# A change to a kernel

A Trainium2 kernel in raw Bass. Each change is traced through the code before it is run; then its result is given, and at the end why.

## The inputs

From the reference program:

~~~python
D_MODEL = 1024
BATCH = 1
SEQ = 256
DEPTH = 2
CHUNK = 64
Q_BLOCK = 128
PLE_DIM = 256
D_FF = 2816
CONV_DIM = 512
CONV_GROUPS = 8
CONV_K = 3
N_HEADS = 8
NOPE_DIM = 128
ROPE_DIM = 64
V_DIM = 128
Q_LORA = 384
KV_LORA = 256
ROPE_THETA = 10000.0
EPS = 1e-6
QK_DIM = NOPE_DIM + ROPE_DIM
ATTN_SCALE = QK_DIM ** -0.5
IN_SPLITS = (CONV_DIM, CONV_DIM, CONV_DIM, Q_LORA, KV_LORA, ROPE_DIM, D_MODEL, D_MODEL)
IN_COLS = sum(IN_SPLITS)
GLA_HEADS = 4
GLA_DK = D_MODEL // 2 // GLA_HEADS
GLA_DV = D_MODEL // GLA_HEADS
GLA_GATE_RANK = 16
GLA_TAU = 16.0
GLA_CHUNK = 64
NSA_HEADS = 16
NSA_GROUPS = 4
NSA_HPG = NSA_HEADS // NSA_GROUPS
NSA_HEAD_DIM = D_MODEL // NSA_HEADS
CMP_BLOCK = 32
CMP_STRIDE = 16
CMP_HIDDEN = 256
SLC_BLOCK = 64
SLC_TOP_N = 16
WINDOW = 512
ROPE_THETA_2 = 500000.0
ROT_DIM = NSA_HEAD_DIM // 4
N_EXPERTS = 16
N_EXPERT_GROUPS = 4
EXPERTS_PER_GROUP = N_EXPERTS // N_EXPERT_GROUPS
TOP_K = 2
D_FF_EXPERT = D_MODEL // 4
DN_ALPHA = (2 * DEPTH) ** 0.25
def setup_inputs(seed=0):
    out = dict(first_inputs(seed))
    for name, value in second_inputs(seed + 1).items():
        if name != "x":
            out[name + "_2"] = value
    return out
def setup_inputs(seed=0):
    import zlib
    import numpy as np
    out = dict(_drawn_inputs(seed))
    spreads = {}
    factors = {'nsa_cmp_pe_2': 2.721}
    for name, (base, spread) in spreads.items():
        noise = np.random.default_rng([zlib.crc32(name.encode()), seed]).standard_normal(out[name].shape)
        drawn = base * np.exp(spread * noise) if base else spread * noise
        out[name] = __import__('jax').numpy.asarray(drawn.astype(out[name].dtype))
    for name, factor in factors.items():
        out[name] = (out[name] * factor).astype(out[name].dtype)
    return out
~~~

## The kernel

This version passes the check below. Parts that the changes do not touch are left out, as marked.

~~~python
import math
from contextlib import ExitStack, contextmanager
import numpy as np
import concourse.bass as bass
from concourse import mybir
F32 = mybir.dt.float32
F32R = mybir.dt.float32r
BF16 = mybir.dt.bfloat16
I32 = mybir.dt.int32
ALU = mybir.AluOpType
ACT = mybir.ActivationFunctionType
AX = mybir.AxisListType
P = 128
T = 256
TT = T // P
D = 1024
KD = D // P
DEPTH = 2
DFF = 2816
CONV = 512
QL, KVL, ROPE, NOPE, VD, NH = 384, 256, 64, 128, 128, 8
QKD = NOPE + ROPE
SCALE = QKD ** -0.5
CHUNK = 64
EPS, LN_EPS = 1e-6, 1e-5
GH, GDK, GDV, GRANK, GTAU = 4, 128, 256, 16, 16.0
NHEADS, NG, HPG, DH = 16, 4, 4, 64
# ... lines 28 to 31 left out
NE, EG = 16, 4
# ... lines 33 to 56 left out
MASK_COLS = 2 * 3 * P
LAYER_SMALL = dict(ffn1=8, mix=8, qn=3, kvn=2, conv=12, ffn2=8, ple=8)
# ... lines 59 to 78 left out
LAYER_AT, _ = offsets(LAYER_SMALL)
# ... lines 80 to 117 left out
    seen = end[None, None, :] <= pos[:, :, None]
# ... lines 119 to 147 left out
def weight_stream(a):
# ... lines 149 to 180 left out
    q, k, v, _, r = np.split(w, np.cumsum([nk, nk, nv, GRANK]), axis=1)
# ... lines 182 to 185 left out
    q, kc, vc, ks, vs, kw, vw, _ = np.split(w, np.cumsum([NHEADS * DH] + [n] * 6), axis=1)
# ... lines 187 to 228 left out
class Seen:
    def __init__(self, who, per_trip):
        self.who, self.per_trip, self.count, self.loops = who, per_trip, {}, []
    def more(self, sem, n=1, tag=""):
        key = sem.name + tag
        self.count[key] = self.count.get(key, 0) + n
        return self.at(sem, tag)
    def at(self, sem, tag=""):
# ... lines 237 to 244 left out
    def loop(self, engine, label, trips):
        before = dict(self.count)
# ... lines 247 to 254 left out
def two_blocks(nc, per_trip, stream, consts, masks, smalls, x_in, p_in, pos_in, out):
    n_units = stream.shape[0]
    with ExitStack() as ctx:
        def sb(name, shape, dt=F32):
            return ctx.enter_context(nc.sbuf_tensor(name, shape, dt))
        def sem(name):
            return ctx.enter_context(nc.semaphore(name))
# ... lines 262 to 276 left out
        mask_bf = sb("mask_bf", [P, MASK_COLS], BF16)
        ident_bf = sb("ident_bf", [P, P], BF16)
        zero = sb("zero", [P, 512], BF16)
        stats = sb("stats", [P, 64])
# ... lines 281 to 283 left out
        y_hi = nc.alloc_sbuf_tensor_at("y_hi", [P, KD, T], F32R, offset=y_at)
        y_lo = nc.alloc_sbuf_tensor_at("y_lo", [P, KD, T], F32R, offset=y_at + 4 * KD * T)
        raw_y = nc.alloc_sbuf_tensor_at("raw_y", [P, 2, UNIT], F32, offset=y_at)
        slots_x = nc.alloc_sbuf_tensor_at("slots_x", [P, BLOCKS, 2, KD, P], F32R, offset=arena_at)
        psa = ctx.enter_context(nc.psum_tensor("psa", [P, 4, 512], F32))
        psd = ctx.enter_context(nc.psum_tensor("psd", [P, 4, 512], F32))
# ... lines 290 to 295 left out
        def view(at, *shape):
            n = math.prod(shape)
            v = arena[:, at:at + n]
            if len(shape) == 1:
                return v
            names = "abcd"[:len(shape)]
            return v.rearrange(f"p ({' '.join(names)}) -> p {' '.join(names)}",
                               **{c: s for c, s in zip(names, shape)})
# ... lines 304 to 312 left out
        ident, ones = const("ident"), const("ones")
# ... lines 314 to 336 left out
        probs1 = view(14860, 3, 384)
# ... lines 338 to 342 left out
        probs_t1 = [t[:].rearrange("p a t -> p (a t)")[:, 0:384] for t in (side, act_gate)]
# ... lines 344 to 382 left out
        parts_bn = stats[:, 0:48].rearrange("p (a j s) -> p a j s", a=TT, s=6)
        tok_mv = stats[:, 48:52].rearrange("p (a s) -> p a s", s=2)
        tok_rstd, tok_shift = stats[:, 52:54], stats[:, 54:56]
        rms_by_token = stats[:, 56:58]
        turn_psd = [psd_of(b) for b in range(4)]
        turn_rest = [psd_of(0), psd_of(1), psa_of(1), psa_of(3)]
        nsa_q = view(0, KD, T)
# ... lines 390 to 396 stand in the diff
        nsa_vc = view(14336, 2, 2, P)
        nsa_hid_rows = view(11264, 2, CHID)
        nsa_s = view(12288, TT, NHEADS, 16)
        nsa_p = view(12800, TT, NHEADS, 16)
        nsa_pt = view(11264, NG, T)
        nsa_probs = view(12288, 3, 384)
        nsa_probs_t = [view(13440 + 384 * i, 384) for i in range(2)]
        nsa_hid = view(15360, 4, 60)
        nsa_kcm = view(15600, 64)
        nsa_kct = view(15664, 64)
# ... lines 407 to 412 stand in the diff
        pool_ready = sem("pool_ready")
        raw_full = [sem(f"raw_full{s}") for s in range(SLOTS + 3)]
        raw_rest = [sem(f"raw_rest{s}") for s in range(SLOTS)]
        hi_done = sem("hi_done")
# ... lines 417 to 433 left out
        xh_ready = sem("xh_ready")
        x_ready = sem("x_ready")
        s_done = sem("s_done")
        nmax_ready = sem("nmax_ready")
        exp_done = sem("exp_done")
        p_ready = sem("p_ready")
        t_done = sem("t_done")
        pt_ready = sem("pt_ready")
        pv_done = sem("pv_done")
        o_done = sem("o_done")
# ... lines 444 to 446 left out
        pt_copied = sem("pt_copied")
        for_act = sem("for_act")
        for_pe = sem("for_pe")
        act_out = sem("act_out")
        pe_out = sem("pe_out")
        pe_to_act = sem("pe_to_act")
# ... lines 453 to 458 stand in the diff
        tok_rstd_ready = sem("tok_rstd_ready")
        shift_ready = sem("shift_ready")
        first_normal, second_normal = sem("first_normal"), sem("second_normal")
# ... lines 462 to 476 left out
        def pair(bank):
            return psa[:, bank, :].rearrange("p (a t) -> p a t", a=2)
# ... lines 479 to 487 left out
        def _(sp):
# ... lines 489 to 541 left out
        def _(pool):
# ... lines 543 to 551 left out
            pool.tensor_copy(ident_bf[:], ident).then_inc(pool_ready, 1)
# ... lines 553 to 555 left out
            for kind in range(2):
                pool.wait_ge(keys_copied, kind + 1)
                pool.tensor_tensor(x32[:, 2 * kind:2 * kind + 2, :], nsa_k32[:, kind],
                                   const("cosk").unsqueeze(1).broadcast_to([P, 2, T]),
                                   ALU.mult).then_inc(keys_by_cos, 1)
# ... lines 561 to 566 stand in the diff
            seen.more(unit_done, SLOTS, "result")
            ring = [0]
            def step(ins):
                ins.then_inc(act_step, 1)
                act.wait_ge(act_step, seen.more(act_step))
            moe_ring = []
            def split_hi():
                s = ring[0] % SLOTS
                ring[0] += 1
                if moe_ring:
# ... lines 577 to 579 left out
                    act.activation(w_hi[:, s, :], raws[r], ACT.Copy).then_inc(hi_done, 2)
# ... lines 581 to 583 left out
                act.activation(w_hi[:, s, UNIT_HALVES[0]], raw[:, s, UNIT_HALVES[0]], ACT.Copy).then_inc(hi_done, 1)
                act.wait_ge(raw_rest[s], seen.more(raw_rest[s], 16))
                act.activation(w_hi[:, s, UNIT_HALVES[1]], raw[:, s, UNIT_HALVES[1]], ACT.Copy).then_inc(hi_done, 1)
            def split_x(pieces, src, hi, to=0):
                for a, b in pieces:
                    act.wait_ge(x32_ready, seen.more(x32_ready))
                    act.activation(hi[:, to + a:to + b, :], src[:, a:b, :], ACT.Copy).then_inc(xh_ready, 1)
            def operand_piece(j, gains, hi):
# ... lines 592 to 594 left out
                ins.then_inc(xh_ready, 1)
# ... lines 596 to 609 left out
            def inverse_root(mean_square, features=D, eps=EPS):
# ... lines 611 to 613 left out
                act.activation(rstd[:], rstd[:], ACT.Exp, scale=-0.5).then_inc(rstd_ready, 1)
            def token_norm(i, z, banks, split=False):
# ... lines 616 to 618 left out
                act.activation(tok_rstd, tok_rstd, ACT.Exp, scale=-0.5).then_inc(tok_rstd_ready, 1)
                act.wait_ge(shift_ready, seen.more(shift_ready))
                for tt in range(TT):
                    ins = act.activation(normal(tt, 1), z(tt, 1), ACT.Identity, scale=tok_rstd[:, tt:tt + 1],
                                         bias=tok_shift[:, tt:tt + 1])
                ins.then_inc(second_normal, 1)
                def scale_and_shift(pair_of):
                    act.wait_ge(turned, seen.more(turned, 2))
                    for k in (2 * pair_of, 2 * pair_of + 1):
                        c = i * KD + k
                        ins = act.activation(h[:, k, :], banks[pair_of][:, (k % 2) * T:(k % 2) * T + T], ACT.Identity,
                                             scale=small("ln_g")[:, c:c + 1], bias=small("ln_b")[:, c:c + 1])
# ... lines 631 to 634 left out
                def high(j):
                    lo, hi = PIECES[j]
                    act.activation(x_hi[:, lo:hi, :], h[:, lo:hi, :], ACT.Copy).then_inc(xh_ready, 1)
# ... lines 638 to 653 left out
            def feed_forward(label, trips, hid_to=y_hi):
                def trip(first):
# ... lines 656 to 668 left out
                    act.activation(hid_to[:, 0:2, :], side[:], ACT.Copy).then_inc(hid_hi, 1)
# ... lines 670 to 674 left out
            def moe(last):
                def tokens_hi(half):
                    for tt in range(TT):
                        act.wait_ge(token_out, seen.more(token_out))
                        act.activation(token_h[:, tt, 512 * half:512 * half + 512], psa[:, 2 * half + tt, :],
                                       ACT.Copy).then_inc(token_hi, 1)
                def slots(k, part):
                    act.wait_ge(gathered, seen.more(gathered))
                    bs = gather_blocks[part]
                    act.activation(slots_x[:, bs, 0, k, :],
                                   gather_banks[(2 * k + part) % 6][:, 0:P * (bs.stop - bs.start)].rearrange(
                                       "p (b s) -> p b s", s=P), ACT.Copy).then_inc(slots_hi, 1)
# ... lines 687 to 690 left out
                def hidden_hi(n):
                    act.wait_ge(moe_turned, seen.more(moe_turned))
                    act.activation(hid_h[:, n % 2], psa[:, 2 + n % 2, 0:SIDE].rearrange("p (k s) -> p k s", k=2),
                                   ACT.Copy).then_inc(moe_hid_hi, 1)
                def out_hi(b):
                    for half in range(2):
# ... lines 697 to 700 left out
                        act.activation(y_h[:, b, 512 * half:512 * half + 512], psd[:, 2 * (b % 2) + half, :],
                                       ACT.Copy).then_inc(moe_out_hi, 1)
# ... lines 703 to 705 left out
                act.activation(logits_t[0:NE, :], psd[0:NE, 0, 0:T], ACT.Copy).then_inc(logits_copied, 1)
# ... lines 707 to 714 left out
                for n in range(TILES):
# ... lines 716 to 719 left out
                    if n == 0:
                        act.wait_ge(one_hot_turned, seen.more(one_hot_turned))
                        act.activation(one_hot_t[:, 0:2, :], psd[:, 2, :].rearrange("p (b t) -> p b t", b=2), ACT.Copy)
                        act.activation(one_hot_t[:, 2:4, :], psa[:, 2, :].rearrange("p (b t) -> p b t", b=2), ACT.Copy)
                        act.activation(one_hot_t[:, 4, :], psa[:, 3, 0:T], ACT.Copy).then_inc(one_hot_copied, 1)
                    if n >= EG and n % EG == 0:
                        out_hi(n // EG - 1)
                    if more or not last:
                        split_hi()
                    hidden_hi(n)
# ... lines 730 to 736 stand in the diff
                        act.wait_ge(nmax_ready, seen.more(nmax_ready))
                        b = 8 * (t % 4)
                        act.activation(probs[:, t % 3, 0:P], psa[:, t % 4, 0:P], ACT.Exp,
                                       bias=stats[:, b + 2:b + 3], scale=scale, accum_out=stats[:, b + 4:b + 5])
                        act.activation(probs[:, t % 3, P:384], psa[:, t % 4, P:384], ACT.Exp,
                                       bias=stats[:, b + 3:b + 4], scale=scale,
                                       accum_out=stats[:, b + 5:b + 6]).then_inc(exp_done, 1)
# ... lines 744 to 751 stand in the diff
            split_hi()
            split_hi()
            squares()
            with seen.loop(act, "layers", DEPTH) as l:
# ... lines 756 to 766 left out
                act.activation(cos1, trig_x[:, 1, :], ACT.Sin).then_inc(act_out, 1)
# ... lines 768 to 772 left out
                act.activation(rstd_low[:], rstd_low[:], ACT.Exp, scale=-0.5).then_inc(rstd_ready, 1)
                units(4)
                split_x([(0, 3)], q_c, y_hi, to=4)
                split_x([(0, 2)], kv_c, y_hi)
                units(4)
                act.wait_ge(for_act, seen.more(for_act))
                act.activation(g_conv, g_conv, ACT.Sigmoid).then_inc(act_out, 1)
                units(4)
                split_x([(0, 4)], conv_c, x_hi)
# ... lines 782 to 788 stand in the diff
                act.activation(x_hi[:, 6:8, :], p_all[:, bass.ds(l * 2, 2), :], ACT.Copy).then_inc(act_out, 1)
                feed_forward("ffn2", FF_TRIPS, x_hi)
                operand(gain("ple"), y_hi)
                units(2, lambda j: act.activation(g_mla[:, 4 * j:4 * j + 4, :], four(j), ACT.Copy).then_inc(gate_out, 1))
# ... lines 793 to 814 left out
            act.activation(gla_t, gla_t, ACT.Ln, bias=1.0).then_inc(act_out, 1)
# ... lines 816 to 819 left out
            act.activation(gla_kend, gla_t, ACT.Exp, scale=1.0 / GTAU).then_inc(act_out, 1)
# ... lines 821 to 825 left out
            for i in range(GH):
                act.wait_ge(pe_to_act, seen.more(pe_to_act))
                act.activation(sq8[:, 2 * i:2 * i + 2, :], pair(i), ACT.Square).then_inc(head_squared, 1)
            logs_and_powers()
            act.wait_ge(stat_done, seen.more(stat_done))
            step(act.activation(gla_rs, psd[:, 0:2, :].rearrange("p a (b t) -> p (a b) t", b=2), ACT.Ln,
                                bias=LN_EPS, scale=1.0 / GDV))
            act.activation(gla_rs, gla_rs, ACT.Exp, scale=-0.5).then_inc(rstd_ready, 1)
# ... lines 834 to 841 left out
            for a in range(2):
# ... lines 843 to 847 left out
                act.activation(by_block(y_hi, a)[:, :, 60:62], pe_both, ACT.Copy).then_inc(xh_ready, 1)
            units(2)
            act.wait_ge(pe_to_act, seen.more(pe_to_act))
            act.activation(nsa_gates, psa[:, 2, 0:96].rearrange("p (a c) -> p a c", a=2),
                           ACT.Sigmoid).then_inc(act_out, 1)
            units(2 + 2 + 1)
            act.wait_ge(for_act, seen.more(for_act))
            act.activation(nsa_hid, nsa_hid, ACT.Silu).then_inc(act_out, 1)
# ... lines 856 to 872 stand in the diff
            moe(last=True)
            token_norm(3, scattered, turn_rest)
        @block.vector
        def _(dve):
# ... lines 877 to 879 left out
            def step(ins):
                ins.then_inc(dve_step, 1)
                dve.wait_ge(dve_step, seen.more(dve_step))
            def mark(signal):
                dve.drain().then_inc(signal, 1)
            def settle():
                dve.drain()
            moe_ring = []
            def split_lo():
                s = ring[0] % SLOTS
                ring[0] += 1
                if moe_ring:
                    r = moe_ring.pop(0)
                    dve.wait_ge(hi_done, seen.more(hi_done, 2))
                    dve.tensor_tensor(w_lo[:, s, :], raws[r], w_hi[:, s, :], ALU.subtract).then_inc(lo_done, 2)
                    return
                for c in UNIT_HALVES:
                    dve.wait_ge(hi_done, seen.more(hi_done))
                    dve.tensor_tensor(w_lo[:, s, c], raw[:, s, c], w_hi[:, s, c], ALU.subtract).then_inc(lo_done, 1)
            def split_x(pieces, src, hi, lo, to=0):
                for a, b in pieces:
                    dve.wait_ge(xh_ready, seen.more(xh_ready))
                    dve.tensor_tensor(lo[:, to + a:to + b, :], src[:, a:b, :], hi[:, to + a:to + b, :],
                                      ALU.subtract).then_inc(x_ready, 1)
            def operand_lo(j, gains, to):
                dve.wait_ge(xh_ready, seen.more(xh_ready))
# ... lines 906 to 909 left out
                ins.then_inc(x_ready, 1)
            def fold_squares():
                dve.wait_ge(sq_ready, seen.more(sq_ready))
                step(dve.tensor_tensor(x32[:, 0:4, :], x32[:, 0:4, :], x32[:, 4:8, :], ALU.add))
                dve.tensor_tensor(x32[:, 0:2, :], x32[:, 0:2, :], x32[:, 2:4, :], ALU.add).then_inc(folded, 1)
# ... lines 915 to 959 left out
            def feed_forward(label, trips, hid=(y_hi, y_lo), after=None):
                def trip(first):
# ... lines 962 to 966 left out
                    times_rstd(act_gate[:], pair(0)).then_inc(gate_scaled, 1)
# ... lines 968 to 976 left out
                    dve.tensor_tensor(hid[1][:, 0:2, :], side[:], hid[0][:, 0:2, :],
                                      ALU.subtract).then_inc(hid_ready, 1)
# ... lines 979 to 983 left out
                for b in range(4):
# ... lines 985 to 990 left out
                    dve.scalar_tensor_tensor(hb, db, 0.5, hb, ALU.mult, ALU.add).then_inc(norm_in, 1)
                    if b > 0:
                        operand_lo(b - 1, *after)
# ... lines 994 to 1003 stand in the diff
                    if t < items:
                        b, s = 8 * (t % 4), t % 4
                        dve.wait_ge(s_done, seen.more(s_done))
                        dve.tensor_reduce(stats[:, b:b + 1], psa[:, s, 0:P], AX.X, ALU.max)
                        step(dve.tensor_reduce(stats[:, b + 1:b + 2], psa[:, s, P:384], AX.X, ALU.max))
                        dve.tensor_scalar(stats[:, b + 2:b + 4], stats[:, b:b + 2], -scale, None,
                                          ALU.mult).then_inc(nmax_ready, 1)
                    if 0 <= t - 1 < items:
                        u = t - 1
# ... lines 1013 to 1020 stand in the diff
                                          ALU.mult).then_inc(p_ready, 1)
            dve.memset(zero[:], 0.0).then_inc(for_pe, 1)
            dve.sem_inc(lo_done, 2 * SLOTS)
# ... lines 1024 to 1026 left out
            settle()
# ... lines 1028 to 1032 left out
            with seen.loop(dve, "layers", DEPTH) as l:
# ... lines 1034 to 1039 left out
                def low(j):
# ... lines 1041 to 1102 left out
                dve.wait_ge(act_out, seen.more(act_out, 2))
# ... lines 1104 to 1294 left out
            def moe(last):
# ... lines 1296 to 1304 left out
                def slots(k, part):
                    bs = gather_blocks[part]
                    dve.wait_ge(slots_hi, seen.more(slots_hi))
                    dve.tensor_tensor(slots_x[:, bs, 1, k, :],
                                      gather_banks[(2 * k + part) % 6][:, 0:P * (bs.stop - bs.start)].rearrange(
                                          "p (b s) -> p b s", s=P),
                                      slots_x[:, bs, 0, k, :].bitcast(F32), ALU.subtract).then_inc(slots_lo, 1)
# ... lines 1312 to 1316 left out
                def hidden_lo(n):
                    dve.wait_ge(moe_hid_hi, seen.more(moe_hid_hi))
                    dve.tensor_tensor(hid_l[:, n % 2], psa[:, 2 + n % 2, 0:SIDE].rearrange("p (k s) -> p k s", k=2),
                                      hid_h[:, n % 2].bitcast(F32), ALU.subtract).then_inc(moe_hid_lo, 1)
                def out_lo(b):
                    for half in range(2):
                        c = slice(512 * half, 512 * half + 512)
                        dve.wait_ge(moe_out_hi, seen.more(moe_out_hi))
                        dve.tensor_tensor(y_l[:, b, c], psd[:, 2 * (b % 2) + half, :], y_h[:, b, c].bitcast(F32),
                                          ALU.subtract).then_inc(moe_out_lo, 1)
# ... lines 1327 to 1329 left out
                bias = small("b_router").unsqueeze(1).broadcast_to([P, TT, NE])
# ... lines 1331 to 1359 left out
                dve.tensor_tensor(r_tmp.rearrange(by_token, a=TT), r_sel.rearrange(by_token, a=TT),
                                  r_den.unsqueeze(2).broadcast_to([P, TT, NE]), ALU.mult).then_inc(gates_ready, 1)
# ... lines 1362 to 1386 left out
            def shifted(kind):
                dst = nsa_c32[:, kind].rearrange("p (q s) t -> p q s t", s=2)
                src = pair(kind)
                low, high = slice(0, DH), slice(DH, P)
                dve.tensor_copy(dst[low, :, 0, :], src[low])
                dve.tensor_copy(dst[high, :, 0, 0:T - 1], src[low, :, 1:T])
                dve.tensor_copy(dst[low, :, 1, :], src[high])
                return dve.tensor_copy(dst[high, :, 1, 0:T - 1], src[high, :, 1:T])
            def rope(dst, n, c, s, products):
                tmp = x32[:, 0:n, :]
                dve.wait_ge(pe_out, seen.more(pe_out))
                dve.tensor_tensor(tmp, dst, c.unsqueeze(1).broadcast_to([P, n, T]), ALU.mult)
                settle()
# ... lines 1400 to 1406 stand in the diff
                    lo, hi = (by_block(part, a)[:, i0:i0 + 8, 0:60].rearrange("p i (c g) -> p i c g", g=NG)
                              for part in (y_lo, y_hi))
                    dve.tensor_tensor(lo, block_tokens(a, i0), hi, ALU.subtract)
                dve.tensor_tensor(by_block(y_lo, a)[:, :, 60:62], pe_both, by_block(y_hi, a)[:, :, 60:62],
                                  ALU.subtract).then_inc(x_ready, 1)
            for kind in range(2):
                units(1, lambda _: shifted(kind))
# ... lines 1414 to 1424 left out
            dve.memset(nsa_ks, 0.0)
            units(1, None)
            tmp = rope(nsa_q, KD, const("cosk"), const("sink"), psd[:].rearrange("p a (b t) -> p (a b) t", b=2))
            step(dve.tensor_tensor(nsa_q, nsa_q, tmp, ALU.add))
            mark(for_pe)
            def hidden_rows(kind, bank):
                return lambda _: dve.tensor_copy(nsa_hid_rows[0:CROWS, kind, :], psa[0:CROWS, bank, 0:CHID])
# ... lines 1432 to 1438 stand in the diff
            g_c = nsa_gates.rearrange("p a (h r) -> p a h r", r=3)
            top, total, share, seen_gate = (nsa_st[:, i, :] for i in range(4))
            dve.tensor_tensor(seen_gate.rearrange(by_head, a=TT), g_c[:, :, :, 0],
                              const("any_key").unsqueeze(2).broadcast_to([P, TT, NHEADS]), ALU.mult)
            units(1, hidden_rows(1, 0))
            units(1, lambda _: dve.tensor_copy(nsa_k32[:, 0], pair(1)))
# ... lines 1445 to 1448 left out
            dve.tensor_tensor(nsa_hid, hid[:, :, 0:60], stats[:, 32:36].unsqueeze(2).broadcast_to([P, 4, 60]),
                              ALU.add).then_inc(for_act, 1)
            dve.wait_ge(act_out, seen.more(act_out))
# ... lines 1452 to 1474 left out
            def rope_keys(kind, dst, products):
                keys, tmp = nsa_k32[:, kind], x32[:, 2 * kind:2 * kind + 2, :]
# ... lines 1477 to 1489 left out
            dve.tensor_tensor(rows_s, rows_s, top.unsqueeze(2).broadcast_to([P, nrow, 16]),
                              ALU.subtract).then_inc(for_act, 1)
            rope_keys(0, nsa_ks, pair(3))
            dve.wait_ge(act_out, seen.more(act_out))
            step(dve.tensor_reduce(total, rows_p, AX.X, ALU.add))
            step(dve.reciprocal(share, total))
            step(dve.tensor_tensor(share, share, seen_gate, ALU.mult))
            dve.tensor_tensor(nsa_rows.rearrange("p a h c -> p (a h) c")[:, :, 0:16], rows_p,
                              share.unsqueeze(2).broadcast_to([P, nrow, 16]), ALU.mult).then_inc(for_pe, 1)
            rope_keys(1, nsa_kw, pair(2))
            mark(for_pe)
# ... lines 1501 to 1510 stand in the diff
            split_lo()
            moe(last=True)
            token_norm(3, scattered, turn_rest, 2)
        @block.tensor
        def _(pe):
# ... lines 1516 to 1524 left out
            def settle(leave=0):
                while len(pending) > leave:
                    signal = pending.pop(0)
                    pe.wait_ge(signal, seen.more(signal))
            def product(out, w, x, first, last, weights_move=False):
                (wh, wl), (xh, xl) = w, x
                for n, (a, b) in enumerate(((wh, xh), (wh, xl), (wl, xh))):
                    lhs, rhs = (b, a) if weights_move else (a, b)
                    ins = pe.matmul(out, lhs, rhs, start=first and n == 0, stop=last and n == 2,
                                    skip_group_check=True)
                return ins
            def parts(s, a, b):
                return w_hi[:, s, a:b], w_lo[:, s, a:b]
            def columns(outs, nk, x, k0=0, first_wait=()):
                s = take()
                n = len(outs)
                for j, out in enumerate(outs):
                    for k in range(nk):
                        if j == 0 and k in first_wait:
                            pe.wait_ge(x_ready, seen.more(x_ready))
# ... lines 1545 to 1551 left out
            def dense(n, nk, blocks, operand, signal=evac, first_wait=(), k0=0, bank=0,
                      acc=psa):
                banks = max(1, blocks // 2)
                for j in range(n):
                    settle(4 // banks - 1)
                    b0 = 2 * ((bank + j * banks) % 4)
                    columns([block_of(b0 + i, acc) for i in range(blocks)], nk, operand, k0,
                            first_wait if j == 0 else ())
                    if signal is not None:
                        pending.append(signal)
            def stat(out, src, n=KD, signal=stat_done, wait=None, every=KD):
                for k in range(n):
                    if wait is not None and k % every == 0:
# ... lines 1565 to 1568 left out
            def keep_warm(n, bank):
                for _ in range(n):
                    pe.matmul(bank, zero[:, 0:P], zero[:], start=True, stop=True, skip_group_check=True)
            def residual(out, tt, ks, first=False):
                for n, k in enumerate(ks):
                    pe.matmul(out[:, n * P:n * P + P], h[:, k, tt * P:tt * P + P], const("alpha_ident"),
                              start=first and n == 0, stop=False, skip_group_check=True)
# ... lines 1576 to 1589 stand in the diff
            def token_norm(banks):
                keep_warm(12, banks[3])
                for half, ready in enumerate((first_normal, second_normal)):
                    pe.wait_ge(ready, seen.more(ready))
# ... lines 1594 to 1599 left out
            def feed_forward(label, trips, operand=x, hid=y):
                def gate_up(bank, waits=()):
                    columns([block_of(2 * bank), block_of(2 * bank + 1)], KD, operand, 0, waits)
# ... lines 1603 to 1630 left out
            def moe():
# ... lines 1632 to 1639 left out
                for j, piece in enumerate(PIECES):
                    ready = (even_normed, odd_normed)[j % 2]
                    pe.wait_ge(ready, seen.more(ready))
# ... lines 1643 to 1660 left out
                pe.matmul(psa[:, 1, n:n + EG], ones, r_win[:, EG:n], start=False, stop=True,
                          skip_group_check=True).then_inc(ranked, 1)
# ... lines 1663 to 1704 left out
                def scatter(piece, blocks):
                    half, tt = piece // 2, piece % 2
                    for b in blocks:
                        for y_part in (y_h, y_l):
                            ins = pe.matmul(scatter_banks[piece], one_hot_t[:, b, tt * P:tt * P + P],
                                            y_part[:, b, 512 * half:512 * half + 512],
                                            start=b == 0 and y_part is y_h, stop=b == EG and y_part is y_l,
                                            skip_group_check=True)
# ... lines 1713 to 1717 left out
                for b in range(BLOCKS):
                    for tt in range(TT):
                        ins = pe.matmul(psd[:, 3, b * NE:b * NE + NE], one_hot_f[:, tt, b * P:b * P + P],
                                        r_tmp[:, tt * NE:tt * NE + NE], start=b == 0 and tt == 0, stop=tt == 1,
                                        skip_group_check=True)
# ... lines 1723 to 1741 left out
                down(TILES - 1)
                for piece in range(4):
                    residual(scatter_banks[piece], piece % 2, range(4 * (piece // 2), 4 * (piece // 2) + 4))
                for piece in range(4):
# ... lines 1746 to 1756 stand in the diff
                        for n, (a, b) in enumerate(terms):
                            ins = pe.matmul(out[:, P * tt:P * tt + keys], a, b, start=False,
                                            stop=tt == 1 and n == len(terms) - 1, skip_group_check=True)
                    ins.then_inc(s_done, 1)
                def turn(t):
                    pe.wait_ge(p_ready, seen.more(p_ready))
                    for i in range(3):
                        ins = pe.transpose(psd[:, t % 2, P * i:P * i + P], probs[:, t % 3, P * i:P * i + P], ident)
# ... lines 1765 to 1786 stand in the diff
                    if t == 2:
                        settle()
                    if 0 <= t - 2 < items:
# ... lines 1790 to 1797 stand in the diff
            seen.more(norm_in, 4)
            seen.more(sq_ready)
            with seen.loop(pe, "layers", DEPTH):
                feed_forward("ffn1", FF_TRIPS)
                for j, n in enumerate((2, 1, 2, 2)):
                    dense(1, KD, n, x, first_wait=STARTS if j == 0 else (), bank=j)
# ... lines 1804 to 1810 left out
                pe.wait_ge(x_ready, seen.more(x_ready, 2))
# ... lines 1812 to 1830 left out
                dense(2, 4, 4, x, first_wait=(0,), acc=psd)
# ... lines 1832 to 1842 left out
                dense(4, KD, 2, x, signal=None, first_wait=STARTS)
# ... lines 1844 to 1848 left out
                for j in range(4):
                    if j == 2:
                        settle()
                    dense(1, KD, 2, y, signal=None, first_wait=STARTS if j == 0 else (), bank=j)
# ... lines 1853 to 1857 left out
            dense(1, KD, 2, x, first_wait=STARTS)
# ... lines 1859 to 1917 left out
            for i in range(GH):
                for dv in range(2):
                    v0 = i * GDV + dv * P
                    for tt in range(TT):
                        pe.matmul(psa[:, i, dv * T + tt * P:dv * T + tt * P + P], gla_v[:, tt, v0:v0 + P],
                                  gla_scores[:, 2 * i + tt, :], start=dv == 0 and tt == 0, stop=False,
                                  skip_group_check=True)
# ... lines 1925 to 1936 left out
            for bank in range(4):
                pe.wait_ge(heads_read, bank + 1)
# ... lines 1939 to 1949 left out
            dense(2 + 4, KD, 2, x, first_wait=STARTS)
# ... lines 1951 to 1966 left out
            pe.wait_ge(x_ready, seen.more(x_ready))
# ... lines 1968 to 1973 left out
            pe.wait_ge(x_ready, seen.more(x_ready))
# ... lines 1975 to 2021 left out
            for gr in range(NG):
                for tt in range(TT):
                    ins = pe.transpose(psd[:, 2 + gr // 2, (gr % 2) * T + tt * P:(gr % 2) * T + tt * P + P],
                                       nsa_rows[:, tt, 4 * gr:4 * gr + 4, :].rearrange("p a c -> p (a c)"), ident)
# ... lines 2026 to 2044 stand in the diff
def kernel(**inputs):
    import concourse.bacc as bacc
    from concourse.bass_utils import run_bass_kernel_spmd
    a = {name: np.asarray(v) for name, v in inputs.items()}
# ... lines 2049 to 2072 left out
~~~

## The check

Each version is built for the chip and then run in the instruction-level simulator with its race detector on. The run must end, and the outputs must be finite and agree with the reference within bounds. A version can fail by a data race, a semaphore race, a deadlock, NaN or inf, wrong values, a read of memory that it has not written, or a refusal by the build. The simulator fills memory that was never written with NaN and refuses most reads of bytes that still belong to an earlier tile.

## Change 1, to the kernel above

~~~diff
--- before.py
+++ after.py
@@ -390,7 +390,9 @@
         nsa_ks = view(2048, 2, 2, T)
         nsa_kw = view(3072, 2, 2, T)
         nsa_rows = view(4096, TT, NHEADS, 32)
-        nsa_v = view(6144, 2, TT, NG, 192)
+        nsa_v = view(6144, 2, TT, NG, DH)
+        nsa_parts = view(7168, 2, 2 * T)
+        nsa_sum = view(8192, 2, T)
         nsa_k32 = view(9216, 2, 2, T)
         nsa_c32 = view(11264, 2, NG, T)
         nsa_hidr = view(13312, 2, NG, P)
@@ -407,6 +409,8 @@
         nsa_kc = view(15728, 2, 2, 16)
         nsa_gates = view(15984, TT, 48)
         nsa_st = view(16080, 4, 32)
+        nsa_top = view(16208, 4, 2)
+        nsa_den, nsa_share = view(16216, 2, 8), view(16232, 2, 8)
         stream_in = sem("stream_in")
         inputs_in = sem("inputs_in")
         consts_in = sem("consts_in")
@@ -453,6 +457,7 @@
         dve_step = sem("dve_step")
         act_step = sem("act_step")
         heads_read = sem("heads_read")
+        parts_ready, summed, o_summed = sem("parts_ready"), sem("summed"), sem("o_summed")
         h_scaled, r_scaled = sem("h_scaled"), sem("r_scaled")
         z_done = sem("z_done")
         moments_known = sem("moments_known")
@@ -561,6 +566,11 @@
             pool.wait_ge(arena_free, 2)
             pool.iota(slot_ids, [[1, BLOCKS * P]], base=0, channel_multiplier=0,
                       allow_small_or_imprecise_dtypes=True).then_inc(ids_ready, 1)
+            for i in range(KD):
+                pool.wait_ge(parts_ready, i + 1)
+                parts = nsa_parts[:, i % 2].rearrange("p (x b d) -> p x b d", b=2, d=DH)
+                pool.tensor_tensor(nsa_sum[:, i % 2].rearrange("p (x d) -> p x d", d=DH), parts[:, :, 0, :],
+                                   parts[:, :, 1, :], ALU.add).then_inc(summed, 1)
         @block.scalar
         def _(act):
             seen = Seen("act", per_trip)
@@ -730,7 +740,7 @@
                     if more:
                         split_hi()
                 out_hi(BLOCKS - 1)
-            def attention(items, scale, probs, probs_t, per_out):
+            def attention(items, scale, probs, probs_t):
                 act.preload_act_table(ACT.Exp)
                 for t in range(items + 4):
                     if t < items:
@@ -744,8 +754,8 @@
                     if 0 <= t - 2 < items:
                         act.wait_ge(t_done, seen.more(t_done))
                         act.activation(probs_t[t % 2], psd[:, t % 2, 0:384], ACT.Copy).then_inc(pt_ready, 1)
-                    if 0 <= t - 4 and (t - 4) % per_out == per_out - 1:
-                        i = (t - 4) // per_out
+                    if 0 <= t - 4:
+                        i = t - 4
                         act.wait_ge(pv_done, seen.more(pv_done))
                         act.activation(y_hi[:, i, :], psd[:, 2 + i % 2, 0:T], ACT.Copy).then_inc(xh_ready, 1)
             operand(gain_in, x_hi)
@@ -782,7 +792,7 @@
                 act.wait_ge(for_act, seen.more(for_act))
                 act.activation(g_mla, g_mla, ACT.Sigmoid).then_inc(act_out, 1)
                 units(3 + 1 + 1 + 2)
-                attention(NH, SCALE, probs1, probs_t1, 1)
+                attention(NH, SCALE, probs1, probs_t1)
                 pieces_behind(lambda j: split_x([PIECES[j]], merged, x_hi))
                 pieces_behind(lambda j: operand_piece(j, gain("ffn2"), y_hi))
                 squares()
@@ -856,17 +866,34 @@
             units(1)
             act.preload_act_table(ACT.Exp)
             act.wait_ge(for_act, seen.more(for_act))
-            act.activation(nsa_p, nsa_s, ACT.Exp, scale=DH ** -0.5).then_inc(act_out, 1)
+            act.activation(nsa_p, nsa_s, ACT.Exp).then_inc(act_out, 1)
             units(1)
             split_hi()
             act.wait_ge(unit_done, seen.more(unit_done, tag="result"))
             for tt in range(TT):
-                ins = act.activation(nsa_v[:, :, tt, :, DH:2 * DH],
+                ins = act.activation(nsa_v[:, :, tt],
                                      psa[:, tt, :].rearrange("p (b g d) -> p b g d", b=2, g=NG), ACT.Copy)
             ins.then_inc(evac, 1)
             act.wait_ge(pe_to_act, seen.more(pe_to_act))
             act.activation(nsa_pt, four(1, psd), ACT.Copy).then_inc(pt_copied, 1)
-            attention(2 * NHEADS, DH ** -0.5, nsa_probs, nsa_probs_t, 4)
+            items = 2 * NHEADS
+            for t in range(items + 7):
+                if t < items:
+                    i, branch, side_of = t // 4, t % 4 // 2, t % 2
+                    c = 2 * side_of + branch
+                    act.wait_ge(nmax_ready, seen.more(nmax_ready))
+                    act.activation(nsa_probs[:, t % 3, 0:P], psa[:, t % 3, 0:P], ACT.Exp,
+                                   bias=nsa_top[:, t % 4, 0:1], accum_out=nsa_den[:, i % 2, c:c + 1])
+                    act.activation(nsa_probs[:, t % 3, P:384], psa[:, t % 3, P:384], ACT.Exp,
+                                   bias=nsa_top[:, t % 4, 1:2],
+                                   accum_out=nsa_den[:, i % 2, 4 + c:5 + c]).then_inc(exp_done, 1)
+                if 0 <= t - 2 < items:
+                    act.wait_ge(t_done, seen.more(t_done))
+                    act.activation(nsa_probs_t[t % 2], psd[:, t % 2, 0:384], ACT.Copy).then_inc(pt_ready, 1)
+                if t >= 10 and (t - 10) % 4 == 0:
+                    i = (t - 10) // 4
+                    act.wait_ge(o_summed, seen.more(o_summed))
+                    act.activation(y_hi[:, i, :], psa[:, 3, 0:T], ACT.Copy).then_inc(xh_ready, 1)
             units(4)
             token_norm(2, projected, turn_psd)
             split_hi()
@@ -994,10 +1021,10 @@
                 operand_lo(3, *after)
             def copy_to(dst, width=2):
                 return lambda j: dve.tensor_copy(dst[:, 2 * j:2 * j + width, :], pair(j % 4)[:, 0:width, :])
-            def attention(items, scale, probs, gate=None, per_out=1):
+            def attention(items, scale, probs):
                 for t in range(items + 5):
-                    if 0 <= t - 5 and (t - 5) % per_out == per_out - 1:
-                        i = (t - 5) // per_out
+                    if 0 <= t - 5:
+                        i = t - 5
                         dve.wait_ge(xh_ready, seen.more(xh_ready))
                         dve.tensor_tensor(y_lo[:, i, :], psd[:, 2 + i % 2, 0:T], y_hi[:, i, :],
                                           ALU.subtract).then_inc(o_done, 1)
@@ -1013,8 +1040,6 @@
                         b = 8 * (u % 4)
                         dve.wait_ge(exp_done, seen.more(exp_done))
                         step(dve.reciprocal(stats[:, b + 6:b + 8], stats[:, b + 4:b + 6]))
-                        if gate is not None:
-                            step(dve.tensor_tensor(stats[:, b + 6:b + 8], stats[:, b + 6:b + 8], gate(u), ALU.mult))
                         pu = probs[:, u % 3, :]
                         dve.tensor_scalar(pu[:, 0:P], pu[:, 0:P], stats[:, b + 6:b + 7], None, ALU.mult)
                         dve.tensor_scalar(pu[:, P:384], pu[:, P:384], stats[:, b + 7:b + 8], None,
@@ -1400,7 +1425,8 @@
                 step(dve.tensor_tensor(dst, products, s.unsqueeze(1).broadcast_to([P, n, T]), ALU.mult))
                 return tmp
             def query_to(j):
-                return lambda _: dve.tensor_copy(nsa_q[:, 2 * j:2 * j + 2, :], pair((2 + j) % 4))
+                return lambda _: dve.tensor_scalar(nsa_q[:, 2 * j:2 * j + 2, :], pair((2 + j) % 4), DH ** -0.5,
+                                                    None, ALU.mult)
             def block_low(a):
                 dve.wait_ge(xh_ready, seen.more(xh_ready))
                 for i0 in (0, 8):
@@ -1432,7 +1458,6 @@
             units(1, hidden_rows(0, 3))
             dve.memset(nsa_kw, 0.0)
             dve.memset(nsa_rows, 0.0)
-            dve.memset(nsa_v, 0.0)
             units(1, None)
             dve.wait_ge(act_out, seen.more(act_out))
             by_head = "p (a h) -> p a h"
@@ -1501,10 +1526,33 @@
             mark(arena_free)
             units(1, None)
             seen.more(unit_done, tag="result")
-            def branch_gate(t):
-                head, branch = t // 2, t % 2
-                return g_c[:, :, head, 1 + branch]
-            attention(2 * NHEADS, DH ** -0.5, nsa_probs, branch_gate, per_out=4)
+            items = 2 * NHEADS
+            seen.more(pv_done, DEPTH * NH)
+            for t in range(items + 8):
+                if t >= 11 and (t - 11) % 4 == 0:
+                    i = (t - 11) // 4
+                    dve.wait_ge(xh_ready, seen.more(xh_ready))
+                    dve.tensor_tensor(y_lo[:, i, :], psa[:, 3, 0:T], y_hi[:, i, :], ALU.subtract).then_inc(o_done, 1)
+                if t < items:
+                    dve.wait_ge(s_done, seen.more(s_done))
+                    dve.tensor_reduce(nsa_top[:, t % 4, 0:1], psa[:, t % 3, 0:P], AX.X, ALU.max, negate=True)
+                    dve.tensor_reduce(nsa_top[:, t % 4, 1:2], psa[:, t % 3, P:384], AX.X, ALU.max,
+                                      negate=True).then_inc(nmax_ready, 1)
+                if t >= 6 and (t - 6) % 4 == 0 and t - 6 < items:
+                    i = (t - 6) // 4
+                    share = nsa_share[:, i % 2]
+                    dve.wait_ge(exp_done, seen.more(exp_done, 4))
+                    step(dve.reciprocal(share, nsa_den[:, i % 2]))
+                    by_part = share.rearrange("p (a s b) -> p a s b", a=TT, s=2)
+                    dve.tensor_tensor(by_part, by_part, g_c[:, :, 2 * i:2 * i + 2, 1:3], ALU.mult)
+                if t >= 7 and (t - 7) % 4 == 0 and t - 7 < items:
+                    i = (t - 7) // 4
+                    settle()
+                    dve.wait_ge(pv_done, seen.more(pv_done))
+                    dve.tensor_tensor(nsa_parts[:, i % 2].rearrange("p (x d) -> p x d", d=DH),
+                                      psd[:, 2 + i % 2, :].rearrange("p (x d) -> p x d", d=DH),
+                                      nsa_share[:, i % 2].unsqueeze(2).broadcast_to([P, 8, DH]),
+                                      ALU.mult).then_inc(parts_ready, 1)
             split_lo()
             units(4, projected_moments)
             token_norm(2, projected, turn_psd, 4)
@@ -1576,14 +1624,16 @@
             def projected_residual(bank):
                 for tt in range(TT):
                     residual(psa[:, bank, tt * T:tt * T + T], tt, (2 * bank, 2 * bank + 1), first=tt == 0)
-            def out_projection(first_wait=()):
+            def out_projection(first_wait=(), ready=x_ready, late_residual=False):
                 for j in range(4):
                     s = take()
+                    if j == 3 and late_residual:
+                        projected_residual(3)
                     for tt in range(TT):
                         t0 = slice(tt * P, tt * P + P)
                         for k in range(KD):
                             if j == 0 and tt == 0 and k in first_wait:
-                                pe.wait_ge(x_ready, seen.more(x_ready))
+                                pe.wait_ge(ready, seen.more(ready))
                             ins = product(psa[:, j, tt * T:tt * T + T], parts(s, k * SIDE, k * SIDE + SIDE),
                                           (y_hi[:, k, t0], y_lo[:, k, t0]), False, k == KD - 1, True)
                     ins.then_inc(unit_done, 1)
@@ -1746,11 +1796,15 @@
                     if piece % 2 == 0:
                         pe.wait_ge(moe_out_lo, seen.more(moe_out_lo))
                     scatter(piece, (EG,)).then_inc(z_done, 1)
-            def attention(items, mask, scores, lhs_v, probs, probs_t, per_out=1, before=None, meanwhile=None):
+            def diagonal(out, mask):
+                by_tile = "p (x c) -> p x c"
+                pe.matmul(out.rearrange(by_tile, c=P)[:, 0:3:2, :], ident_bf[:],
+                          mask_bf[:, mask * 384:mask * 384 + 384].rearrange(by_tile, c=P)[:, 0:3:2, :], start=True,
+                          stop=False, skip_group_check=True)
+            def attention(items, mask, scores, lhs_v, probs, probs_t):
                 def score(t):
                     out = psa[:, t % 4, 0:384]
-                    pe.matmul(out, ident_bf[:], mask_bf[:, mask * 384:mask * 384 + 384], start=True, stop=False,
-                              skip_group_check=True)
+                    diagonal(out, mask)
                     for tt in range(TT):
                         keys = P * (tt + 1)
                         terms = scores(t, tt, keys)
@@ -1765,22 +1819,13 @@
                     ins.then_inc(t_done, 1)
                 def weigh(t):
                     pe.wait_ge(pt_ready, seen.more(pt_ready))
-                    first, last = t % per_out == 0, t % per_out == per_out - 1
-                    i = t // per_out
-                    if first and i >= 2:
+                    if t >= 2:
                         pe.wait_ge(o_done, seen.more(o_done))
-                    out = psd[:, 2 + i % 2, 0:T]
-                    opened = False
-                    if first and before is not None:
-                        pe.matmul(out, *before(i), start=True, stop=False, skip_group_check=True)
-                        opened = True
+                    out = psd[:, 2 + t % 2, 0:T]
                     v0, v1 = lhs_v(t)
-                    pe.matmul(out, v0, probs_t[t % 2][:, 0:T], start=first and not opened, stop=False,
-                              skip_group_check=True)
-                    ins = pe.matmul(out[:, P:T], v1, probs_t[t % 2][:, T:384], start=False, stop=last,
-                                    skip_group_check=True)
-                    if last:
-                        ins.then_inc(pv_done, 1)
+                    pe.matmul(out, v0, probs_t[t % 2][:, 0:T], start=True, stop=False, skip_group_check=True)
+                    pe.matmul(out[:, P:T], v1, probs_t[t % 2][:, T:384], start=False, stop=True,
+                              skip_group_check=True).then_inc(pv_done, 1)
                 for t in range(items + 3):
                     if t < items:
                         score(t)
@@ -1790,8 +1835,6 @@
                         turn(t - 2)
                     if 0 <= t - 3:
                         weigh(t - 3)
-                if meanwhile is not None:
-                    meanwhile()
                 pe.wait_ge(o_done, seen.more(o_done, 2))
             pe.wait_ge(for_pe, seen.more(for_pe))
             keep_warm(44, psa_of(2))
@@ -2026,19 +2069,63 @@
             ins.then_inc(pe_to_act, 1)
             settle()
             pe.wait_ge(for_pe, seen.more(for_pe))
-            pe.wait_ge(pt_copied, 1)
-            def nsa_scores(t, tt, keys):
-                head, branch = t // 2, t % 2
-                k = (nsa_ks, nsa_kw)[branch]
-                return [(nsa_q[:, head // 2, tt * P:tt * P + P], k[:, head // 8, head % 2, 0:keys])]
-            def nsa_values(t):
-                head, branch = t // 2, t % 2
-                c = DH if head % 2 == 0 else 0
-                return [nsa_v[:, branch, k, 2 * (head // 8) + head % 2, c:c + P] for k in range(TT)]
-            attention(2 * NHEADS, 1, nsa_scores, nsa_values, nsa_probs, nsa_probs_t, 4,
-                      lambda j: (nsa_vc[:, j // 4, j % 2, :], nsa_pt[:, j // 2, :]),
-                      meanwhile=lambda: [projected_residual(bank) for bank in range(4)])
-            out_projection()
+            def nsa_score(t):
+                i, branch, side_of = t // 4, t % 4 // 2, t % 2
+                out = psa[:, t % 3, 0:384]
+                diagonal(out, 1)
+                for tt in range(TT):
+                    keys = P * (tt + 1)
+                    ins = pe.matmul(out[:, P * tt:P * tt + keys], nsa_q[:, i, tt * P:tt * P + P],
+                                    (nsa_ks, nsa_kw)[branch][:, i // 4, side_of, 0:keys], start=False, stop=tt == 1,
+                                    skip_group_check=True)
+                ins.then_inc(s_done, 1)
+            def nsa_turn(t):
+                pe.wait_ge(exp_done, seen.more(exp_done))
+                for i in range(3):
+                    ins = pe.transpose(psd[:, t % 2, P * i:P * i + P], nsa_probs[:, t % 3, P * i:P * i + P], ident)
+                ins.then_inc(t_done, 1)
+            def nsa_weigh(t):
+                i, branch, side_of = t // 4, t % 4 // 2, t % 2
+                if t == 0:
+                    pe.wait_ge(pt_copied, 1)
+                pe.wait_ge(pt_ready, seen.more(pt_ready))
+                if t % 4 == 0 and i >= 2:
+                    pe.wait_ge(parts_ready, seen.more(parts_ready))
+                turned_p = nsa_probs_t[t % 2]
+                v0, v1 = (nsa_v[:, branch, k, 2 * (i // 4) + side_of, :] for k in range(TT))
+                c = P * side_of + DH * branch
+                low, high = psd[:, 2 + i % 2, c:c + DH], psd[:, 2 + i % 2, T + c:T + c + DH]
+                pe.matmul(low, turned_p[:, 0:P], v0, start=True, stop=True, skip_group_check=True)
+                pe.matmul(high, turned_p[:, P:T], v0, start=True, stop=False, skip_group_check=True)
+                ins = pe.matmul(high, turned_p[:, T:384], v1, start=False, stop=True, skip_group_check=True)
+                if t % 4 == 3:
+                    ins.then_inc(pv_done, 1)
+            def nsa_gather(i):
+                if i >= 1:
+                    pe.wait_ge(o_done, seen.more(o_done))
+                out = psa[:, 3, 0:T]
+                pe.matmul(out, nsa_vc[:, i // 4, i % 2, :], nsa_pt[:, i // 2, :], start=True, stop=False,
+                          skip_group_check=True)
+                pe.wait_ge(summed, seen.more(summed))
+                for tt in range(TT):
+                    ins = pe.matmul(out[:, tt * P:tt * P + P], nsa_sum[:, i % 2, tt * P:tt * P + P], ident,
+                                    start=False, stop=tt == 1, skip_group_check=True)
+                ins.then_inc(o_summed, 1)
+            items = 2 * NHEADS
+            seen.more(exp_done, DEPTH * NH)
+            for t in range(items + 6):
+                if t < items:
+                    nsa_score(t)
+                if 0 <= t - 2 < items:
+                    nsa_turn(t - 2)
+                if 0 <= t - 3 < items:
+                    nsa_weigh(t - 3)
+                if t == items + 3:
+                    for bank in range(3):
+                        projected_residual(bank)
+                if t >= 9 and (t - 9) % 4 == 0:
+                    nsa_gather((t - 9) // 4)
+            out_projection((KD - 1,), o_done, late_residual=True)
             token_norm(turn_psd)
             moe()
             token_norm(turn_rest)
~~~

### Trace

1. Hunks in order.
- Views: `nsa_v` shrinks to (2,TT,NG,64); new `nsa_parts`, `nsa_sum`, `nsa_top`, `nsa_den`, `nsa_share`; semaphores `parts_ready`, `summed`, `o_summed`.
- Pool: eight adds from `nsa_parts` into `nsa_sum`.
- Scalar: MLA attention loses `per_out`; `nsa_p` loses its scale; `nsa_v` is written without padding; a new 39-trip NSA loop.
- Vector: MLA attention loses gate and `per_out`; `query_to` scales by 1/8; the `nsa_v` memset goes; a new 40-trip loop.
- Tensor: `out_projection` gets `ready` and `late_residual`; `diagonal` replaces the full mask product; a new 38-trip loop.

2. Space. `nsa_v` is 2·2·4·64 = 1024, so 6144..7168; `nsa_parts` 7168..8192; `nsa_sum` 8192..8704. The old `nsa_v` held 6144..9216 and was live through attention, so anything placed beside it then stays clear. `nsa_st` ends at 16208; `nsa_top` ends at 16216, `nsa_den` at 16232, `nsa_share` at 16248. The arena's length and the place of `slot_ids` are left out, so those 40 columns cannot be checked against them.

3. First writes. Does removing the memset expose unwritten bytes? `nsa_weigh` reads `nsa_v[:, branch, k, group, :]`, 64 wide, and the two copies over `tt` fill all of them. Every `nsa_den` column is an `accum_out`: c = 2·side+branch covers 0..3, and 4+c covers 4..7. `nsa_parts` is filled by one product of 512 columns. Closed.

4. Does `diagonal` lose the middle block? It opens columns 0:128 and 256:384. The Trainium skill's PSUM page says `first_mm` clears the bits of the whole bank and that a later product overwrites where the bit is clear, element by element. The tt=1 product over 128:384 therefore overwrites 128:256 and adds on 256:384. The value is right if the mask is zero for queries 128..255 against keys 0..127. The mask construction is left out; at SEQ 256 all four selection blocks fit the top 16 and the window is 512, so causality alone leaves that block open for NSA. The MLA mask is not printed, though its code computes that block too.

5. Scale. `nsa_q` is scaled before rope, which is linear, so both rope terms carry 1/8. The compressed exp drops its scale and the new exps use scale 1 with bias from a negated maximum, `negate=True`. The mask is now unscaled and thus only stronger. Consistent.

6. Index mapping. Item t has i=t//4, branch=t%4//2, side=t%2, head 2i+side. Keys `i//4, side` equal the old `head//8, head%2`; the value group `2*(i//4)+side` is also the old one. `low` is block 0 times v0; `high` is block 1 times v0 plus block 2 times v1. Column = 256·tt+128·side+64·branch, so x = 4tt+2side+branch, matching `nsa_den` and the `(a s b)` view times `g_c[:, :, 2i:2i+2, 1:3]`. Pool folds b, giving 128·tt+64·side+d. The product with `ident` turns that into (side,d) by token, even head in rows 0..63, as the old padding gave.

7. Can the repeated starts in one `psd` bank spoil sums? `low` starts and stops alone. `high` starts, clearing bits but not data, and its second product follows at once. No other accumulation is open in that bank. Closed.

8. Score ring of three. Score(t) overwrites bank t%3, last read by exp(t-3). Turn(t-3) ran in trip t-1 after waiting on `exp_done`, before score(t). For t=3, trip 2 turned item 0. The reduces precede `nmax_ready`, hence the exp. `nsa_top` at t%4 is older still, so covered. `nsa_probs[t%3]`: ACT in trip t-1 waits for `t_done` of t-3. `nsa_probs_t[u%2]`: `t_done(u)` comes after weigh(u-2) in PE order. `psd[u%2]`: turn(u) follows weigh(u-2), which waited for `pt_ready`.

9. First use of banks. ACT reads `psd` 2 and 3 for `nsa_pt`. Weigh(0) waits `pt_copied`. Turn(0) waits for exp(0), which follows every earlier ACT read. Score(0) no longer waits for `pt_copied`, but `psa` 0 and 1 were read with an `evac` increment and `settle()` precedes; DVE's reads of pairs 2 and 3 precede `mark(for_pe)`. The `pending` entries for that unit lie in left-out lines; `dense` appends `evac` by default.

10. Semaphore counts. PE adds 16 to `exp_done`, DVE adds 16 to `pv_done`, each DEPTH·NH = 2·8, which the MLA loops produced. DVE's `exp_done` rises by 4 per pair, total 32. `xh_ready` and `o_done` each get 8; PE waits for 7 in gathers and one in the projection. `parts_ready`: PE at i=2 waits for one, meaning parts(0), the reader of bank 2. Pool waits i+1 from zero. `p_ready` is unused by NSA on both sides.

11. Vector neighbours. In trip 6 `step(reciprocal)` waits before the in-place gate product; in trip 7 `settle()` stands before the share is read. Rewriting `nsa_den[i%2]` starts with exp(4i), which waits for `nmax_ready(4i)`, issued after reciprocal(i-2) at trip 4i-2. Closed.

12. Reuse of `nsa_parts[i%2]`. Is Pool's read of i-2 ordered before DVE writes i? PE's own wait for the bank in `nsa_weigh` is on `parts_ready`. But DVE at trip 4i+3 waits `xh_ready` for i-2, from ACT after `o_summed`, from PE after `summed`. Parts(i) comes at 4i+7. For i=2 that is trip 11 before trip 15. The same chain protects `nsa_sum`, since gather(i-2) had finished.

13. Deadlock. Gather(0) at PE trip 9 needs DVE trip 7, which needs score(7), exp(3) and weigh(3) of PE trip 6: all earlier. ACT trip 10 needs gather(0); DVE trip 11 needs ACT trip 10; gather(1) at PE trip 13 needs both `o_done(0)` and DVE trip 11, which needs score(11) and weigh(7) of PE trip 10. Weigh(8) at trip 11 needs parts(0) from DVE trip 7. The last gather is at 37 (i=7), ACT at 38, DVE at 39; the parts end at 35. No cycle.

14. Tail. `projected_residual(0..2)` in trip 35 follows turn(31) of trip 33, so every score bank is read. In `out_projection` k=0..6 are covered by `o_done(6)` at gather(7); k=7 waits for `o_done(7)`. Bank 3 is rewritten only at j=3, after that wait. `take()` before the wait may need DVE's later `split_lo`, but DVE then needs nothing further from PE than gather(7).

15. Operands. Pool touches only SBUF. The new vector products have at most one PSUM input each. The `nsa_v` copy keeps equal shapes. Masks use two 128-column runs on both sides.

16. Weighing. No fault follows from the printed lines. The riskiest access is DVE's rewrite of `nsa_parts` against Pool, closed by the `dve.wait_ge(xh_ready, ...)` of trip 4i+3. Remaining doubt lies in the arena past 16208 and the MLA mask's middle block. The forecast is that it passes.

Verdict before the run: it passes the check (chance of passing: 83 in 100).

### Result

The version passed the check.

## Why change 1 passed

A near version failed with a data race:

~~~text
PsumBankConflict: PSUM bank conflict (core 0): DVE READ(psa) and the earlier PE WRITE(psa) both use PSUM bank 0, partitions 0-31, and nothing orders them: the earlier instruction is PE instruction #12556 and engine DVE is only synchronized with PE instructions through #12544.
Prior Instruction I-10773 :  PE Matmult out=[dt.float32@psa_set+128:[[2048, 128], [1, 256]]] in=[dt.float32@arena_49_set+3328:[[16384, 128], [1, 256]], dt.float32@arena_49_set+128:[[16384, 128], [1, 128]]] start_tensor_calc=False stop_tensor_calc=True tile_size=(128, 128) tile_position=(0, 0)  update:S[s_done]++1
[cut]
~~~

From that version to this one:

~~~diff
--- before.py
+++ after.py
@@ -1528,4 +1528,5 @@
             seen.more(unit_done, tag="result")
             items = 2 * NHEADS
+            seen.more(pv_done, DEPTH * NH)
             for t in range(items + 8):
                 if t >= 11 and (t - 11) % 4 == 0:
@@ -2112,4 +2113,5 @@
                 ins.then_inc(o_summed, 1)
             items = 2 * NHEADS
+            seen.more(exp_done, DEPTH * NH)
             for t in range(items + 6):
                 if t < items:
~~~

The pass could most easily have broken at the restart of a semaphore count. `exp_done` already stands at DEPTH·NH = 16 from the MLA attention, where Vector waited on it and PE did not. PE now waits on it in `nsa_turn`, so its own count must begin at 16. `seen.more(exp_done, DEPTH * NH)` does that; turn(0) then waits for the exp of item 0. That wait also frees the score ring: item 3 reuses bank 0 (3 % 3), and trip 3 runs score(3) before weigh(0).

The near version lacks that line. Its waits for the first 16 items are met by old increments, so nothing holds score(3) back. The message fits: the PE write carries `s_done`, goes to bank 0 from column 128 for 256 columns, and reads arena 3328 (`nsa_kw`, i = 0, side 1) and 128 (`nsa_q`, second token tile). That is item 3. The message names a DVE read of `psa` in bank 0, but its instruction is cut; it is likely the `tensor_reduce` of item 0.

The twin line for `pv_done` gives Vector the same start; without it the product into `nsa_parts` could read `psd` before `nsa_weigh` ends (not run alone). The rule comes from the code: no printed line resets a semaphore, so a new waiter must count every earlier increment. That unordered engines may not share a bank within one 32-partition quadrant is in the message and in the Trainium skill's PSUM page.

The trace in hindsight. The forecast was right. Step 10 decided it: it counted 2·8 = 16 for both semaphores and named the MLA loops as the source. Step 8 then showed that turn(t-3) protects bank t%3, the chain that the near version loses. Steps 2, 4, 9 and 14 rested partly on left-out lines: the arena's end and `slot_ids`, the masks' middle block, the `pending` entries and `take()`. The pass settles these doubts for the simulator and the check's inputs, and nothing about the chip.

To carry over. When a change makes another engine wait on a semaphore that earlier phases have already raised, check that the engine's own expected count starts at the total of those increments, and follow which buffer reuse depends on that wait.
